# Conditioned mixer block with convolution, bidirectional recurrence and gated feed-forward network

A Trainium2 kernel in Tile, and a series of changes to it. Each change is traced through the code, then its result is given.

The kernel normalises 512 token rows and 256 context rows, applies scale and shift columns computed from the conditioning vectors, and runs two branches: a 31-tap gated convolution and a bidirectional gated linear recurrence. Each operand of the `mm3` matmuls is split into a high and a low F32R part, and `mm3` accumulates three products in PSUM. The weights of these matmuls follow one list built by `queue`: `dma_to` loads them, and `cvt_to` converts them ahead of use, most of them into the four `whi` and `wlo` slots, with a copy on `S` and a subtraction on `G`. The branches are projected, added to the residual, and passed through a feed-forward part whose 3x3 depthwise convolution runs on `V` except for its centre tap, while `fill` interleaves the 31-tap convolution with the recurrence. Data dependencies and the release of tile slots order the engines, and under `tc.manual_schedule()` each engine takes its instructions in the written order.

## The inputs

The reference program's inputs, by name, type and shape:

~~~text
x: float32 [1, 512, 1024]
c: float32 [1, 1024]
ctx: float32 [1, 256, 1024]
c_ctx: float32 [1024]
w_ada: float32 [1, 1024, 6144]
b_ada: float32 [1, 6144]
g_pre_mix: float32 [1, 1024]
g_post_mix: float32 [1, 1024]
g_pre_ffn: float32 [1, 1024]
g_post_ffn: float32 [1, 1024]
w_in: float32 [1, 1024, 6144]
dw_conv: float32 [1, 31, 1024]
ln_conv_g: float32 [1, 1024]
ln_conv_b: float32 [1, 1024]
w_proj_conv: float32 [1, 1024, 1024]
lru_conv_w: float32 [1, 4, 1024]
lru_conv_b: float32 [1, 1024]
w_rgate: float32 [1, 2, 16, 64, 64]
b_rgate: float32 [1, 2, 1024]
w_igate: float32 [1, 2, 16, 64, 64]
b_igate: float32 [1, 2, 1024]
lru_lambda: float32 [1, 2, 1024]
w_proj_lru: float32 [1, 1024, 1024]
w_out: float32 [1, 1024, 1024]
w_up: float32 [1, 1024, 5120]
dw_ffn: float32 [1, 3, 3, 5120]
w_down: float32 [1, 2560, 1024]
~~~

## The kernel

This version passes the check below.

~~~python
from contextlib import ExitStack
import concourse.bass as bass
import concourse.tile as tile
from concourse import mybir
from concourse._compat import with_exitstack
from concourse.masks import make_identity
F32 = mybir.dt.float32
F32R = mybir.dt.float32r
AF = mybir.ActivationFunctionType
ALU = mybir.AluOpType
PSUM = bass.MemoryType.PSUM
D = 1024
NB = 8
T = 512
TC = 256
TA = T + TC
FW = 20
GW = 64
GH = T // GW
EPS = 1e-6
_COLS = [("b_ada", 48), ("g_pre_mix", 8), ("g_pre_ffn", 8),
         ("ln_g", 8), ("ln_b", 8), ("lru_b", 8), ("b_r", 16), ("b_i", 16), ("lam", 16), ("c", 8), ("c_ctx", 8),
         ("lru_w", 32), ("dw31", 248), ("dw9", 360)]
_OFF = {}
_n = 0
for _name, _w in _COLS:
    _OFF[_name] = (_n, _w)
    _n += _w
NP = _n
@with_exitstack
def backbone_kernel(es: ExitStack, tc: tile.TileContext, x, ctxt, par, rows, wadq, wada, win, wgate, wpc, wpl, wout,
                    wup, wdn, out):
    nc = tc.nc
    V, S, G, PE = nc.vector, nc.scalar, nc.gpsimd, nc.tensor
    es.enter_context(tc.manual_schedule())
    const = es.enter_context(tc.tile_pool(name="const", bufs=1))
    ring = es.enter_context(tc.tile_pool(name="ring", bufs=1))
    tmp = es.enter_context(tc.tile_pool(name="tmp", bufs=4))
    st = es.enter_context(tc.tile_pool(name="st", bufs=4))
    pa = es.enter_context(tc.tile_pool(name="pa", bufs=1))
    pd = es.enter_context(tc.tile_pool(name="pd", bufs=1))
    es_g = ExitStack()
    pg = es_g.enter_context(tc.tile_pool(name="pg", bufs=1))
    ps_cv = es.enter_context(tc.tile_pool(name="ps_cv", bufs=2, space=PSUM))
    ps_mm = es.enter_context(tc.tile_pool(name="ps_mm", bufs=2, space=PSUM))
    P = const.tile([128, NP], F32, name="P")
    nc.sync.dma_start(out=P, in_=par)
    def col(name, i=0, n=None):
        o, w = _OFF[name]
        return P[:, o + i:o + (w if n is None else i + n)]
    idn = const.tile([128, 128], F32, name="idn")
    make_identity(nc, idn)
    ones = const.tile([128, 128], F32, name="ones")
    G.memset(ones, 1.0)
    mones = const.tile([128, 128], F32, name="mones")
    G.memset(mones, 1.0 / D)
    def flat(t):
        return t.rearrange("p a b -> p (a b)") if len(t.shape) == 3 else t
    def mm2(name):
        return ps_mm.tile([128, 1024], F32, tag="mm2", name=name)
    def mm1(name):
        return ps_mm.tile([128, 512], F32, tag="mm1", name=name)
    turn = [0]
    def mm_any(name):
        turn[0] += 1
        return mm1(name) if turn[0] % 2 else mm2(name)[:, 0:512]
    def cv_tile(name):
        return ps_cv.tile([128, 512], F32, tag="cv", name=name)
    def t_tile(name):
        return tmp.tile([128, 512], F32, tag="t", name=name)
    seq, index, raws, ready, pos = [], {}, {}, {}, {"dma": 0, "cvt": 0}
    def queue(key, src, shape, dst=None, raw=False):
        index[key] = len(seq)
        seq.append((src, shape, dst, raw))
    def dma_to(i):
        while pos["dma"] < min(len(seq), i + 1):
            n = pos["dma"]
            src, shape, _, _ = seq[n]
            if n < 5:
                raws[n] = pq.tile([128] + shape, F32, tag="wa", bufs=10, name="raw")
            else:
                raws[n] = ring.tile([128] + shape, F32, tag="raw", bufs=3, name="raw")
            nc.sync.dma_start(out=raws[n], in_=src)
            pos["dma"] += 1
    def cvt_to(i):
        while pos["cvt"] < min(len(seq), i + 1):
            n = pos["cvt"]
            dma_to(n)
            _, shape, dst, raw = seq[n]
            if raw:
                ready[n] = raws.pop(n)
            else:
                if dst is None:
                    hl = (ring.tile([128] + shape, F32R, tag="whi", bufs=4, name="whi"),
                          ring.tile([128] + shape, F32R, tag="wlo", bufs=4, name="wlo"))
                else:
                    hl = dst()
                t = raws.pop(n)
                S.activation(out=flat(hl[0]), in_=flat(t), func=AF.Copy)
                G.tensor_sub(flat(hl[1]), flat(t), flat(hl[0]))
                ready[n] = hl
            pos["cvt"] += 1
    def W(key, look=2, ahead=2):
        i = index[key]
        cvt_to(i + look)
        dma_to(i + look + ahead)
        return ready[i]
    def mm3(o, lh, ll, rh, rl, first, last):
        PE.matmul(o, lh, rh, start=first, stop=False)
        PE.matmul(o, lh, rl, start=False, stop=False)
        PE.matmul(o, ll, rh, start=False, stop=last)
    def split(src, hi, lo):
        S.activation(out=hi, in_=src, func=AF.Copy)
        V.tensor_sub(lo, src, hi)
    def block(ps, w, rh, rl, ks=range(NB)):
        hi, lo = w
        for k in ks:
            mm3(ps, hi[:, k, :], lo[:, k, :], rh[:, k, :], rl[:, k, :], k == 0, k == NB - 1)
    def rstd_of(ss, name):
        sd = st.tile([128, 1], F32, tag="sd", name="sd" + name)
        S.activation(out=sd, in_=ss, func=AF.Sqrt, scale=1.0 / D, bias=EPS)
        r = st.tile([128, 1], F32, tag="rs", name="rs" + name)
        V.reciprocal(r, sd)
        return r
    es_r = ExitStack()
    ph = es_r.enter_context(tc.tile_pool(name="ph", bufs=1, side="right", reuse_waits="tile"))
    es_q = ExitStack()
    pq = es_q.enter_context(tc.tile_pool(name="pq", bufs=1, side="right", reuse_waits="tile"))
    xs = pg.tile([128, 4, D], F32, tag="g", name="xs")
    xnT = pd.tile([128, NB, T], F32, tag="d", name="xnT")
    Ahi = pa.tile([128, NB, T], F32R, name="Ahi")
    Alo = pa.tile([128, NB, T], F32R, name="Alo")
    chi = ph.tile([128, NB, TC], F32R, name="chi")
    clo = ph.tile([128, NB, TC], F32R, name="clo")
    xcT = pq.tile([128, NB, TC], F32, name="xcT")
    w0h = ph.tile([128, NB, 128], F32R, name="w0h")
    w0l = ph.tile([128, NB, 128], F32R, name="w0l")
    wb = [NB, 128]
    queue(("xr", 0), win[16], wb)
    queue(("g", 0), win[8], wb)
    queue(("v", 0), win[0], wb)
    queue(("g", 1), win[9], wb)
    queue(("v", 1), win[1], wb, lambda: (w0h, w0l))
    for b in range(1, NB):
        queue(("xr", b), win[16 + b], wb)
        queue(("gate", b - 1), wgate[b - 1], [4, 128])
        if b + 1 < NB:
            queue(("g", b + 1), win[9 + b], wb)
            queue(("v", b + 1), win[1 + b], wb)
    for b in range(NB):
        queue(("gt", b), win[24 + b], wb)
        if b == 0:
            queue(("gate", 7), wgate[7], [4, 128])
    for b in range(NB):
        queue(("gb", b), win[40 + b], wb)
        queue(("yb", b), wpl[b], wb)
    ada_n = [(m, k) for m in (2, 4, 3, 5) for k in range(NB)]
    for b in range(NB):
        queue(("ga", b), win[32 + b], wb)
    for b in range(NB):
        queue(("ya", b), wpc[b], wb)
        for m, k in ada_n[16 + b:17 + b]:
            queue(("wa", m, k), wada[m - 2, :, k, :], [D], raw=True)
        if 1 < b:
            queue(("wo", b - 2), wout[128 * b - 256:128 * b - 128, :], [D], lambda b=b: wo_dst(b - 2))
    for k in (6, 7):
        queue(("wo", k), wout[128 * k:128 * k + 128, :], [D], lambda k=k: wo_dst(k))
    for i in range(FW):
        for s in range(2):
            queue(("up", i, s), wup[i + FW * (1 - s)], wb, (lambda s=s: up_dst(s)) if i == 2 else None)
        if i == 3 or i >= 4 and i % 2 == 0:
            j = 0 if i == 3 else (i - 2) // 2
            queue(("dn", j), wdn[0, j], [2, 512])
    queue(("dn", 9), wdn[0, 9], [2, 512])
    def norm_a(src_rows, slot, junk):
        nc.sync.dma_start(out=slot, in_=src_rows)
        ss = st.tile([128, 1], F32, tag="ss", name="ss")
        S.activation(out=junk, in_=slot, func=AF.Square, accum_out=ss)
        r = rstd_of(ss, "x")
        V.tensor_scalar(out=slot, in0=slot, scalar1=r, scalar2=None, op0=ALU.mult)
    def norm_b(slot, dst):
        for h in range(2):
            ps = cv_tile("tp_ps")
            for k in range(4):
                PE.transpose(ps[:, 128 * k:128 * k + 128], slot[:, 512 * h + 128 * k:512 * h + 128 * k + 128], idn)
            V.tensor_copy(dst[:, 4 * h:4 * h + 4, :], ps.rearrange("p (k t) -> p k t", k=4))
    sT = const.tile([128, NB, 32], F32, name="sT")
    G.memset(sT, 0.0)
    for v, nm in ((0, "c"), (1, "c_ctx")):
        S.activation(out=sT[:, :, v:v + 1], in_=col(nm).unsqueeze(2), func=AF.Silu)
    sp = t_tile("sp")
    e, w, z2, y = (sp[:, 16 * i:16 * i + 16] for i in range(4))
    shalf = const.tile([128, 16], F32, name="shalf")
    nshalf = const.tile([128, 16], F32, name="nshalf")
    lam = col("lam")
    S.activation(out=e, in_=lam, func=AF.Abs)
    S.activation(out=e, in_=e, func=AF.Exp, scale=-1.0)
    V.tensor_scalar(out=w, in0=e, scalar1=2.0, scalar2=None, op0=ALU.add)
    V.reciprocal(w, w)
    V.tensor_mul(w, w, e)
    V.tensor_mul(z2, w, w)
    terms = [1.0 / (2 * i + 1) for i in range(9)]
    V.tensor_scalar(out=y, in0=z2, scalar1=terms[8], scalar2=terms[7], op0=ALU.mult, op1=ALU.add)
    for i in range(6, -1, -1):
        V.tensor_mul(y, y, z2)
        V.tensor_scalar(out=y, in0=y, scalar1=terms[i], scalar2=None, op0=ALU.add)
    V.tensor_mul(y, y, w)
    V.tensor_scalar(out=e, in0=lam, scalar1=-1.0, scalar2=0.0, op0=ALU.mult, op1=ALU.max)
    V.scalar_tensor_tensor(out=y, in0=y, scalar=2.0, in1=e, op0=ALU.mult, op1=ALU.add)
    V.tensor_scalar(out=shalf, in0=y, scalar1=4.0, scalar2=None, op0=ALU.mult)
    V.tensor_scalar(out=nshalf, in0=y, scalar1=-4.0, scalar2=None, op0=ALU.mult)
    hbr = const.tile([128, 16], F32, name="hbr")
    hbi = const.tile([128, 16], F32, name="hbi")
    V.tensor_scalar(out=hbr, in0=col("b_r"), scalar1=0.5, scalar2=None, op0=ALU.mult)
    V.tensor_scalar(out=hbi, in0=col("b_i"), scalar1=0.5, scalar2=None, op0=ALU.mult)
    V.tensor_scalar(out=col("dw31"), in0=col("dw31"), scalar1=0.5, scalar2=None, op0=ALU.mult)
    for t in range(5):
        if t < 4:
            norm_a(x[128 * t:128 * t + 128, :], xs[:, t, :], flat(Alo[:, 2 * t:2 * t + 2, :]))
        if t:
            norm_b(xs[:, t - 1, :], xnT[:, :, 128 * t - 128:128 * t])
    adl = const.tile([128, 48], F32, name="adl")
    adc = const.tile([128, 16], F32, name="adc")
    gsl = const.tile([128, 8], F32, name="gsl")
    gsc = const.tile([128, 8], F32, name="gsc")
    wq = {}
    def ada_load(q):
        for k2 in range(4):
            wq[q, k2] = pq.tile([128, 2, 512], F32, tag="wa", bufs=10, name="wa")
            nc.sync.dma_start(out=wq[q, k2], in_=wadq[q, :, 2 * k2:2 * k2 + 2, :])
    def ada_q(q):
        big = cv_tile("ada_ps")
        acc = big[:, 0:128]
        for k2 in range(4):
            w = wq[q, k2]
            for k in range(2):
                for j in range(4):
                    PE.matmul(acc[32 * j:32 * j + 32, :], sT[:, 2 * k2 + k, :], w[:, k, 128 * j:128 * j + 128],
                              start=k2 == 0 and k == 0, stop=k2 == 3 and k == 1)
        R = t_tile("R")
        V.tensor_copy(R[:, 0:128], acc)
        tp = big[:, 128:256]
        PE.transpose(tp, R[:, 0:128], idn)
        tv = tp.rearrange("p (m j v) -> p m j v", m=2, j=2)
        for v, dst, gs in ((0, adl, gsl), (1, adc, gsc)):
            V.tensor_add(dst[:, 0:16].rearrange("p (m b) -> p m b", m=2)[:, :, 2 * q:2 * q + 2], tv[:, :, :, v],
                         col("b_ada", 0, 16).rearrange("p (m b) -> p m b", m=2)[:, :, 2 * q:2 * q + 2])
            V.scalar_tensor_tensor(out=gs[:, 2 * q:2 * q + 2], in0=dst[:, 8 + 2 * q:10 + 2 * q], scalar=1.0,
                                   in1=col("g_pre_mix", 2 * q, 2), op0=ALU.add, op1=ALU.mult)
            if v == 0:
                hs = []
                for k in (2 * q, 2 * q + 1):
                    h = t_tile("h")
                    V.tensor_scalar(out=h, in0=xnT[:, k, :], scalar1=gsl[:, k:k + 1], scalar2=adl[:, k:k + 1],
                                    op0=ALU.mult, op1=ALU.add)
                    hs.append(h)
                for k, h in zip((2 * q, 2 * q + 1), hs):
                    split(h, Ahi[:, k, :], Alo[:, k, :])
    psA, psC = mm2("xr_ps"), mm2("vg_ps")
    psB = [mm1("g_ps"), mm1("v_ps")]
    first = [(("xr", 0), psA[:, 0:512]), (("g", 0), psB[0]), (("v", 0), psB[1]),
             (("g", 1), psC[:, 512:1024]), (("v", 1), psC[:, 0:512])]
    def firsts(bl, qs):
        for q in qs:
            for n in bl:
                key, ps = first[n]
                block(ps, ready[index[key]], Ahi, Alo, (2 * q, 2 * q + 1))
    ada_load(0)
    dma_to(1)
    ada_load(1)
    dma_to(4)
    ada_load(2)
    ada_load(3)
    cvt_to(1)
    ada_q(0)
    firsts((0, 1), (0,))
    ada_q(1)
    cvt_to(4)
    firsts((0, 1), (1,))
    firsts((2, 3, 4), (0, 1))
    ada_q(2)
    for t in range(2):
        norm_a(ctxt[128 * t:128 * t + 128, :], xs[:, t, :], flat(clo[:, 4 * t:4 * t + 4, :]))
    dma_to(7)
    firsts(range(5), (2,))
    ada_q(3)
    for t in range(2):
        norm_b(xs[:, t, :], xcT[:, :, 128 * t:128 * t + 128])
    firsts(range(5), (3,))
    for k in range(0, NB, 2):
        h = t_tile("h").rearrange("p (a t) -> p a t", a=2)
        for a in range(2):
            V.tensor_scalar(out=h[:, a, :], in0=xcT[:, k + a, :], scalar1=gsc[:, k + a:k + a + 1],
                            scalar2=adc[:, k + a:k + a + 1], op0=ALU.mult, op1=ALU.add)
        split(h, chi[:, k:k + 2, :], clo[:, k:k + 2, :])
    es_q.close()
    pl = es_r.enter_context(tc.tile_pool(name="pl", bufs=2, side="right", reuse_waits="tile"))
    xrp = []
    for i in range(2):
        t = ph.tile([128, 773], F32, name=f"xrp{i}")
        G.memset(t, 0.0)
        xrp.append(t)
    rec = pd.tile([128, NB, T], F32, tag="d", name="rec")
    glu = pg.tile([128, NB, T + 30], F32, tag="g", name="glu")
    G.memset(glu[:, :, 0:15], 0.0)
    G.memset(glu[:, :, T + 15:T + 30], 0.0)
    n_glu = [0]
    lacc = [None]
    def conv31():
        for b0 in range(0, NB, 2):
            while n_glu[0] < b0 + 2:
                yield False
            cv = {}
            for b in (b0, b0 + 1):
                cv[b] = cv_tile("cv31")
                V.tensor_scalar(out=cv[b], in0=glu[:, b, 15:15 + T], scalar1=col("dw31", 31 * b + 15, 1), scalar2=None,
                                op0=ALU.mult)
                yield True
            for k in [i for i in range(1, 31) if i != 15] + [0]:
                for b in (b0, b0 + 1):
                    V.scalar_tensor_tensor(out=cv[b] if k else glu[:, b, 0:T], in0=glu[:, b, k:k + T],
                                           scalar=col("dw31", 31 * b + k, 1), in1=cv[b], op0=ALU.mult, op1=ALU.add)
                    yield True
            if b0 == 2:
                lacc[0] = st.tile([128, T], F32, tag="lnacc", bufs=1, name="lnsum")
                G.tensor_add(lacc[0], glu[:, 0, 0:T], glu[:, 1, 0:T])
            elif b0:
                ln_add(b0 - 2)
        ln_add(NB - 2)
    def ln_add(b0):
        for b in (b0, b0 + 1):
            G.tensor_add(lacc[0], lacc[0], glu[:, b, 0:T])
    filler = conv31()
    def fill(n):
        for _ in range(n):
            if not next(filler, False):
                return
    xcs, lru = {}, {}
    def xr_post(b, ps):
        pad = xrp[b % 2]
        S.activation(out=pad[:, 1:1 + T], in_=ps[:, 0:T], func=AF.Copy)
        S.activation(out=pad[:, 515:515 + TC], in_=ps[:, T:TA], func=AF.Copy)
        lw = [col("lru_w", 4 * b + k, 1) for k in range(4)]
        xw = pl.tile([128, 770], F32, tag="xw", bufs=1, name="xw")
        S.activation(out=xw, in_=pad[:, 0:770], func=AF.Identity, scale=lw[0], bias=col("lru_b", b, 1))
        for k in (1, 2):
            V.scalar_tensor_tensor(out=xw, in0=pad[:, k:k + 770], scalar=lw[k], in1=xw, op0=ALU.mult, op1=ALU.add)
            fill(1)
        xc = pl.tile([128, TA], F32, tag="xc", name="xc")
        V.scalar_tensor_tensor(out=xc[:, 0:T], in0=pad[:, 3:3 + T], scalar=lw[3], in1=xw[:, 0:T],
                               op0=ALU.mult, op1=ALU.add)
        V.scalar_tensor_tensor(out=xc[:, T:TA], in0=pad[:, 517:517 + TC], scalar=lw[3], in1=xw[:, 514:770],
                               op0=ALU.mult, op1=ALU.add)
        xcs[b] = xc
    def xc_split(b):
        xh = pl.tile([128, TA], F32R, tag="xh", bufs=1, name="xh")
        xl = pl.tile([128, TA], F32R, tag="xl", bufs=1, name="xl")
        split(xcs[b], xh, xl)
        xcs[b] = (xcs[b], xh, xl)
    def gates(b, d):
        _, xh, xl = xcs[b]
        gh, gl = ready[index["gate", b]]
        for q in range(2):
            ps = mm2("gate_ps")
            for a0, a1 in ((0, T), (T, TA)):
                mm3(ps[:, a0:a1], gh[:, 2 * d + q, :], gl[:, 2 * d + q, :], xh[:, a0:a1], xl[:, a0:a1], True, True)
            lru[b, d, q] = ps
    def gates_act(b, d):
        i = 8 * d + b
        for q in range(2):
            t = pl.tile([128, TA], F32, tag=f"tg{q}", name=f"tg{q}")
            S.activation(out=t, in_=lru[b, d, q][:, 0:TA], func=AF.Tanh, scale=0.5, bias=(hbr, hbi)[q][:, i:i + 1])
            lru[b, d, q] = t
        tr, ti = lru[b, d, 0], lru[b, d, 1]
        a = pl.tile([128, TA], F32, tag="a", name="a")
        S.activation(out=a, in_=tr, func=AF.Exp, scale=nshalf[:, i:i + 1], bias=nshalf[:, i:i + 1])
        S.activation(out=tr, in_=tr, func=AF.Tanh, scale=shalf[:, i:i + 1], bias=shalf[:, i:i + 1])
        e2 = pl.tile([128, TA], F32, tag="e2", name="e2")
        G.tensor_mul(e2, a, a)
        lru[b, d] = (a, e2)
    def gates_dve(b, d):
        tr, ti = lru[b, d, 0], lru[b, d, 1]
        a, e2 = lru[b, d]
        V.scalar_tensor_tensor(out=ti, in0=ti, scalar=1.0, in1=xcs[b][0], op0=ALU.add, op1=ALU.mult)
        fill(1)
        V.scalar_tensor_tensor(out=e2, in0=e2, scalar=1.0, in1=tr, op0=ALU.add, op1=ALU.mult)
    def scans_act(b):
        for d in range(2):
            e2 = lru[b, d][1]
            S.activation(out=e2, in_=e2, func=AF.Sqrt, scale=0.25)
    def scans(b):
        u = []
        for d in range(2):
            V.tensor_mul(lru[b, d, 1], lru[b, d, 1], lru[b, d][1])
            u.append(lru[b, d, 1])
        av = [lru[b, d][0] for d in range(2)]
        hf, hb = lru[b, 0, 0], lru[b, 1, 0]
        V.tensor_tensor_scan(hf[:, T:TA], av[0][:, T:TA], u[0][:, T:TA], 0.0, ALU.mult, ALU.add)
        V.tensor_tensor_scan(hb[:, TA - 1::-1], av[1][:, TA - 1::-1], u[1][:, TA - 1::-1], 0.0, ALU.mult, ALU.add)
        V.tensor_tensor_scan(rec[:, b, :], av[0][:, 0:T], u[0][:, 0:T], hf[:, TA - 1:TA], ALU.mult, ALU.add)
        G.tensor_add(rec[:, b, :], rec[:, b, :], hb[:, 0:T])
    def gate_act(ps):
        t = t_tile("tg")
        S.activation(out=t, in_=ps, func=AF.Tanh, scale=0.5)
        return t
    def gate_mul(t, ps, dst):
        V.scalar_tensor_tensor(out=dst, in0=t, scalar=1.0, in1=ps, op0=ALU.add, op1=ALU.mult)
    def glu_mul(t, ps, b):
        gate_mul(t, ps, glu[:, b, 15:15 + T])
        n_glu[0] = b + 1
    tb, tcc = gate_act(psB[0]), gate_act(psC[:, 512:1024])
    block(psA[:, T:TA], W(("xr", 0), 5, 2), chi, clo)
    glu_mul(tb, psB[1], 0)
    glu_mul(tcc, psC[:, 0:512], 1)
    xr_post(0, psA)
    xc_split(0)
    pend = None
    for b in range(1, NB):
        ps = mm2("xr_ps")
        w = W(("xr", b))
        block(ps[:, 0:T], w, Ahi, Alo)
        if b >= 2:
            scans_act(b - 2)
        block(ps[:, T:TA], w, chi, clo)
        if pend is not None:
            glu_mul(*pend)
            pend = None
        if b >= 2:
            scans(b - 2)
        fill(4)
        W(("gate", b - 1))
        gates(b - 1, 0)
        xr_post(b, ps)
        gates_act(b - 1, 0)
        if b + 1 < NB:
            psg = mm1("g_ps")
            block(psg, W(("g", b + 1)), Ahi, Alo)
            tg = gate_act(psg)
        gates(b - 1, 1)
        gates_dve(b - 1, 0)
        gates_act(b - 1, 1)
        xc_split(b)
        fill(2)
        if b + 1 < NB:
            psv = mm1("v_ps")
            block(psv, W(("v", b + 1)), Ahi, Alo)
            pend = (tg, psv, b + 1)
        gates_dve(b - 1, 1)
        fill(4)
    gts = {}
    def gt_block(b):
        ps = mm_any("gt_ps")
        block(ps, W(("gt", b)), Ahi, Alo)
        gts[b] = ps
    def gt_post(b):
        t = t_tile("ge")
        S.activation(out=t, in_=gts[b], func=AF.Gelu_apprx_tanh)
        V.tensor_mul(t, t, rec[:, b, :])
        split(t, rgh[:, b, :], rgl[:, b, :])
    scans_act(NB - 2)
    scans(NB - 2)
    gt_block(0)
    fill(4)
    W(("gate", 7))
    gates(7, 0)
    gates_act(7, 0)
    gates(7, 1)
    gates_act(7, 1)
    gates_dve(7, 0)
    gates_dve(7, 1)
    scans_act(7)
    gt_block(1)
    fill(2)
    scans(7)
    es_r.close()
    es_o = ExitStack()
    pw1 = es_o.enter_context(tc.tile_pool(name="pw1", bufs=1, side="right", reuse_waits="tile"))
    es_s = ExitStack()
    prs = es_s.enter_context(tc.tile_pool(name="prs", bufs=1, side="right", reuse_waits="tile"))
    psa = es_s.enter_context(tc.tile_pool(name="psa", bufs=1, side="right", reuse_waits="tile"))
    rgh = prs.tile([128, NB, T], F32R, tag="h", name="rgh")
    rgl = prs.tile([128, NB, T], F32R, tag="l", name="rgl")
    gt_post(0)
    for b in range(2, NB):
        gt_block(b)
        gt_post(b - 1)
        fill(6)
    yb = None
    for b in range(NB):
        psg, ps = mm_any("gb_ps"), mm_any("yb_ps")
        block(psg, W(("gb", b)), Ahi, Alo)
        if b == 0:
            gt_post(NB - 1)
            yb = pd.tile([128, NB, T], F32, tag="d", name="yb")
        fill(7)
        t = gate_act(psg)
        block(ps, W(("yb", b)), rgh, rgl)
        gate_mul(t, ps, yb[:, b, :])
        fill(7)
    fill(1000)
    acc, fin = {}, {}
    def ada_step(i, pool=None):
        m, k = ada_n[i]
        w = ready.pop(index["wa", m, k])
        s = sT[:, k, 0:1]
        for n in range(2):
            wn = w[:, 512 * n:512 * n + 512]
            if k == 0:
                acc[n] = pool.tile([128, 512], F32, tag=f"acc{n}", bufs=1, name="acc") if pool else cv_tile("ada_acc")
                V.tensor_scalar(out=acc[n], in0=wn, scalar1=s, scalar2=None, op0=ALU.mult)
            else:
                if k == NB - 1:
                    fin[m, n] = t_tile("ada_fin")
                V.scalar_tensor_tensor(out=fin[m, n] if k == NB - 1 else acc[n], in0=wn, scalar=s, in1=acc[n],
                                       op0=ALU.mult, op1=ALU.add)
    def ada_rows(m, dst):
        i = 0 if m == 2 else 2
        for n in range(2):
            ns = slice(512 * n, 512 * n + 512)
            ps = cv_tile("ada_row")
            PE.matmul(ps, ones, fin[m, n], start=True, stop=True)
            t = t_tile("ada_b")
            nc.sync.dma_start(out=t, in_=rows[i, ns].partition_broadcast(128))
            V.tensor_add(dst[:, ns], ps, t)
            t = t_tile("ada_g")
            nc.sync.dma_start(out=t, in_=rows[i + 1, ns].partition_broadcast(128))
            V.tensor_mul(dst[:, ns], dst[:, ns], t)
    def ada_cols(m):
        big = cv_tile("ada_cp")
        for j in range(4):
            PE.matmul(big[32 * j:32 * j + 32, 0:256], ones[:, 0:32],
                      fin[m, j // 2][:, 256 * (j % 2):256 * (j % 2) + 256], start=True, stop=True)
        R = t_tile("R2")
        V.tensor_copy(R[:, 0:256], big[:, 0:256])
        tp = big[:, 256:512]
        for q in range(2):
            PE.transpose(tp[:, 128 * q:128 * q + 128], R[:, 128 * q:128 * q + 128], idn)
        V.tensor_add(adl[:, 8 * m:8 * m + 8].rearrange("p (j q) -> p j q", q=2),
                     tp.rearrange("p (q j v) -> p j q v", q=2, j=4)[:, :, :, 0],
                     col("b_ada", 8 * m, 8).rearrange("p (j q) -> p j q", q=2))
    def ada_dma(i):
        m, k = ada_n[i]
        if m == 5:
            t = px.tile([128, D], F32, tag="wa", name="wa")
        else:
            t = pw1.tile([128, D], F32, tag=f"wo{i % 6 // 2}{'hl'[i % 2]}", name="wa")
        nc.sync.dma_start(out=t, in_=wada[m - 2, :, k, :])
        index["wa", m, k] = ("wa", i)
        ready["wa", i] = t
    gs2 = const.tile([128, 8], F32, name="gs2")
    ggb = pw1.tile([128, D], F32, name="ggb")
    ggb2 = const.tile([128, D], F32, name="ggb2")
    sa = psa.tile([128, NB, T], F32, name="sa")
    sq2 = [None, None]
    def ga_block(b):
        ps = mm_any("ga_ps")
        block(ps, W(("ga", b)), Ahi, Alo)
        S.activation(out=sa[:, b, :], in_=ps, func=AF.Tanh, scale=0.5)
    for i in range(6):
        ada_dma(i)
    ga_block(0)
    mean = cv_tile("mean")
    PE.matmul(mean, mones, lacc[0], start=True, stop=True)
    for b in range(NB):
        u = glu[:, b, 0:T]
        V.tensor_sub(u, u, mean)
        if b == 0:
            t = st.tile([128, T], F32, tag="lnacc", bufs=1, name="lnsq")
        else:
            t = ggb[:, 0:T] if b == 1 else t_tile("sq")
        S.activation(out=t, in_=u, func=AF.Square)
        if b < 2:
            sq2[b] = t
        elif b % 2:
            G.tensor_add(sq2[1], sq2[1], t)
        else:
            V.tensor_add(sq2[0], sq2[0], t)
        if b == 3:
            ga_block(1)
    ga_block(2)
    var = cv_tile("var")
    for i in range(2):
        PE.matmul(var, mones, sq2[i], start=i == 0, stop=i == 1)
    rl = st.tile([128, T], F32, tag="lnacc", bufs=1, name="lnrstd")
    S.activation(out=rl, in_=var, func=AF.Sqrt, bias=EPS)
    V.reciprocal(rl, rl)
    slh = prs.tile([128, NB, T], F32R, tag="h", name="slh")
    sll = prs.tile([128, NB, T], F32R, tag="l", name="sll")
    n_ada = 0
    for b in range(NB):
        u = glu[:, b, 0:T]
        V.tensor_mul(u, u, rl)
        S.activation(out=u, in_=u, func=AF.Silu, scale=col("ln_g", b, 1), bias=col("ln_b", b, 1))
        if b:
            u = glu[:, b - 1, 0:T]
            split(u, slh[:, b - 1, :], sll[:, b - 1, :])
        if b in (3, 7):
            ga_block(3 + b // 4)
            for _ in range(2):
                ada_step(n_ada)
                n_ada += 1
                ada_dma(n_ada + 5)
    u = glu[:, NB - 1, 0:T]
    split(u, slh[:, NB - 1, :], sll[:, NB - 1, :])
    for b in (5, 6, 7):
        ga_block(b)
        for _ in range(4):
            ada_step(n_ada)
            n_ada += 1
            if n_ada + 5 < 16:
                ada_dma(n_ada + 5)
            if n_ada == 8:
                ada_rows(2, ggb)
    ada_cols(4)
    V.scalar_tensor_tensor(out=gs2, in0=adl[:, 32:40], scalar=1.0, in1=col("g_pre_ffn"), op0=ALU.add, op1=ALU.mult)
    wog = pg.tile([128, 4, D], F32R, tag="g", name="wog")
    def wo_dst(k):
        if k < 3:
            return (pw1.tile([128, D], F32R, tag=f"wo{k}h", name=f"wo{k}h"),
                    pw1.tile([128, D], F32R, tag=f"wo{k}l", name=f"wo{k}l"))
        if k < 5:
            return wog[:, 2 * k - 6, :], wog[:, 2 * k - 5, :]
        if k < 6:
            return (ring.tile([128, D], F32R, tag="whi", bufs=4, name="whi"),
                    ring.tile([128, D], F32R, tag="wlo", bufs=4, name="wlo"))
        return pw2.tile([128, D], F32R, name=f"wo{k}h"), pw2.tile([128, D], F32R, name=f"wo{k}l")
    def up_dst(s):
        return (wog[:, 2 * s, :].rearrange("p (a b) -> p a b", a=NB),
                wog[:, 2 * s + 1, :].rearrange("p (a b) -> p a b", a=NB))
    def ya_post(b, ps):
        t = t_tile("mm")
        V.scalar_tensor_tensor(out=t, in0=sa[:, b, :], scalar=1.0, in1=ps, op0=ALU.add, op1=ALU.mult)
        V.tensor_add(t, t, yb[:, b, :])
        split(t, Ahi[:, b, :], Alo[:, b, :])
    for b in range(NB):
        ps = mm_any("ya_ps")
        block(ps, W(("ya", b), 4 if b < 6 else 5 if b < 7 else 1, 1), slh, sll)
        ada_step(n_ada)
        n_ada += 1
        ya_post(b, ps)
    ada_cols(3)
    es_s.close()
    es_2 = ExitStack()
    pw2 = es_2.enter_context(tc.tile_pool(name="pw2", bufs=1, side="right", reuse_waits="tile"))
    px = es_2.enter_context(tc.tile_pool(name="px", bufs=2, side="right", reuse_waits="tile"))
    cvt_to(index["wo", 7])
    x2 = pd.tile([128, 4, D], F32, tag="d", name="x2")
    nc.sync.dma_start(out=x2, in_=x.rearrange("(t p) d -> p t d", p=128))
    xns = {}
    def proj(t):
        sl = slice(128 * t, 128 * t + 128)
        ps = mm2("y_ps")
        for k in range(NB):
            wh, wl = ready[index["wo", k]]
            for n in range(2):
                ns = slice(512 * n, 512 * n + 512)
                mm3(ps[:, ns], Ahi[:, k, sl], Alo[:, k, sl], wh[:, ns], wl[:, ns], k == 0, k == NB - 1)
        return ps
    def norm2(t, ps):
        jk = px.tile([128, D], F32, tag="jk", bufs=1, name="jk")
        xw = px.tile([128, D], F32, tag="xw", name="xw2")
        ss = st.tile([128, 1], F32, tag="ss", name="ssy")
        S.activation(out=jk, in_=ps, func=AF.Square, scale=0.5, accum_out=ss)
        V.scalar_tensor_tensor(out=xw, in0=ps, scalar=0.5, in1=ggb, op0=ALU.mult, op1=ALU.mult)
        r = rstd_of(ss, "y")
        V.scalar_tensor_tensor(out=x2[:, t, :], in0=xw, scalar=r, in1=x2[:, t, :], op0=ALU.mult, op1=ALU.add)
        ss = st.tile([128, 1], F32, tag="ss", name="ssx2")
        S.activation(out=jk, in_=x2[:, t, :], func=AF.Square, accum_out=ss)
        r = rstd_of(ss, "h")
        V.tensor_scalar(out=xw, in0=x2[:, t, :], scalar1=r, scalar2=None, op0=ALU.mult)
        xns[t] = xw
    def h2(t):
        sl = slice(128 * t, 128 * t + 128)
        for h in range(2):
            hf = px.tile([128, 4, 128], F32, tag="hf", name="hf")
            tp = cv_tile("h2_ps")
            for k in range(4):
                PE.transpose(tp[:, 128 * k:128 * k + 128], xns[t][:, 512 * h + 128 * k:512 * h + 128 * k + 128], idn)
            for k in range(4):
                b = 4 * h + k
                if h:
                    S.activation(out=hf[:, k, :], in_=tp[:, 128 * k:128 * k + 128], func=AF.Identity,
                                 scale=gs2[:, b:b + 1], bias=adl[:, 24 + b:25 + b])
                else:
                    V.tensor_scalar(out=hf[:, k, :], in0=tp[:, 128 * k:128 * k + 128], scalar1=gs2[:, b:b + 1],
                                    scalar2=adl[:, 24 + b:25 + b], op0=ALU.mult, op1=ALU.add)
            hv.append((hf, 4 * h, sl))
        for hf, k, sl in hv:
            split(hf, Ahi[:, k:k + 4, sl], Alo[:, k:k + 4, sl])
        hv.clear()
    hv = []
    n_ada = 24
    ada_dma(24)
    ada_dma(25)
    for t in range(4):
        ps = proj(t)
        if t:
            cvt_to(index["up", 0, 0] + t - 1)
            dma_to(index["up", 0, 0] + t + 2)
        norm2(t, ps)
        for _ in range(2):
            ada_step(n_ada, px)
            n_ada += 1
            if n_ada + 1 < 32:
                ada_dma(n_ada + 1)
        if t:
            h2(t - 1)
    ups = {}
    lo_t, hi_t = slice(0, 256), slice(256, 512)
    for i in range(3):
        ps = None if i == 0 else mm2("up_ps")
        if i == 1:
            ada_rows(5, ggb2)
        if i == 2:
            h2(3)
        for s in range(2):
            ups[i, s] = mm1("up_ps") if i == 0 else ps[:, 512 * s:512 * s + 512]
            block(ups[i, s][:, 0:256], W(("up", i, s), 3 - s if i < 1 else 1), Ahi[:, :, lo_t], Alo[:, :, lo_t])
    es_2.close()
    es_o.close()
    pz = es.enter_context(tc.tile_pool(name="pz", bufs=1, side="right", reuse_waits="tile"))
    zall = pz.tile([128, 4, GH + 2, GW + 2], F32, tag="z", name="zall")
    G.memset(zall, 0.0)
    zp = [zall[:, i] for i in range(4)]
    def down(i, w, dst, tbs, first, last):
        hi, lo = w
        for t in tbs:
            sl = slice(128 * t, 128 * t + 128)
            mm3(dst[t], ach[:, i, sl], acl[:, i, sl], hi[:, i % 2, :], lo[:, i % 2, :], first, last)
    def down1(i):
        down(i, W(("dn", i // 2)), dn, range(4), i == 0, i == FW - 1)
    zz, cc, fo = {}, {}, {}
    def up_post(i, s, ps):
        z = zp[(2 * i + s) % 4]
        S.activation(out=z[:, 1:1 + GH, 1:1 + GW], in_=ps.rearrange("p (r c) -> p r c", c=GW), func=AF.Copy)
        c = pz.tile([128, GH, GW], F32, tag="cc", bufs=2, name="cc")
        S.activation(out=c, in_=ps.rearrange("p (r c) -> p r c", c=GW), func=AF.Copy,
                     scale=col("dw9", 9 * (i + FW * (1 - s)) + 4, 1))
        zz[i, s], cc[i, s] = z, c
    def act_silu(i):
        S.activation(out=fo[i, 0], in_=fo[i, 0], func=AF.Silu)
    def act_mul(i):
        V.tensor_mul(fo[i, 0], fo[i, 0], fo[i, 1])
        S.activation(out=ach[:, i, :], in_=fo[i, 0], func=AF.Copy)
    def act_lo(i):
        V.tensor_sub(acl[:, i, :], fo[i, 0], ach[:, i, :])
    def conv9(i, hooks):
        cv = [cv_tile("cv9").rearrange("p (r c) -> p r c", c=GW) for _ in range(2)]
        for n, k in enumerate((0, 1, 2, 3, 5, 6, 7, 8)):
            for s in range(2):
                o = cv[s]
                if n == 7:
                    fo[i, s] = t_tile("fo")
                    o = fo[i, s].rearrange("p (r c) -> p r c", c=GW)
                V.scalar_tensor_tensor(out=o, in0=zz[i, s][:, k // 3:k // 3 + GH, k % 3:k % 3 + GW],
                                       scalar=col("dw9", 9 * (i + FW * (1 - s)) + k, 1),
                                       in1=cc[i, s] if n == 0 else cv[s], op0=ALU.mult, op1=ALU.add)
            if n in hooks:
                hooks[n]()
    for i in range(3):
        for s in range(2):
            block(ups[i, s][:, 256:512], ready[index["up", i, s]], Ahi[:, :, hi_t], Alo[:, :, hi_t])
            if i < 2:
                cvt_to(index["up", 3, 0] + 2 * i + s)
                up_post(i, s, ups[i, s])
    es_g.close()
    pact = es.enter_context(tc.tile_pool(name="pact", bufs=1, side="right", reuse_waits="tile"))
    ach = pact.tile([128, FW, T], F32R, name="ach")
    acl = pact.tile([128, FW, T], F32R, name="acl")
    conv9(0, {})
    for i in range(1, FW):
        if i == 1:
            for s in range(2):
                up_post(2, s, ups[2, s])
        if i == 3:
            dna, dnb = mm2("dna"), mm2("dnb")
            dn = [dna[:, 0:512], dna[:, 512:1024], dnb[:, 0:512], dnb[:, 512:1024]]
        if i >= 3:
            for s in range(2):
                ps = mm1("up_ps")
                block(ps, W(("up", i, s)), Ahi, Alo)
                up_post(i, s, ps)
        act_silu(i - 1)
        conv9(i, {1: lambda: act_mul(i - 1), 3: lambda: act_lo(i - 1)})
        if i >= 3:
            if i == 3:
                down1(0)
            down1(i - 2)
    act_silu(FW - 1)
    act_mul(FW - 1)
    act_lo(FW - 1)
    down1(FW - 2)
    down1(FW - 1)
    w2 = pz.tile([128, 4, 512], F32R, tag="z", name="w2")
    def w2_dst(j):
        if 2 <= j <= 5:
            o = 2 * (j - 2)
            return Ahi[:, o:o + 2, :], Alo[:, o:o + 2, :]
        return w2[:, 0:2, :], w2[:, 2:4, :]
    for j in range(10):
        queue(("d2", j), wdn[1, j], [2, 512], (lambda j=j: w2_dst(j)) if 2 <= j <= 6 else None)
    for j in range(2):
        queue(("d2", j + 10), wdn[1, j], [2, 512])
    d2 = [mm1("d2a") for _ in range(2)] + [cv_tile("d2b") for _ in range(2)]
    def final(t):
        ss = st.tile([128, 2], F32, tag="ss2", name="ssf")
        for n, ps in enumerate((dn[t], d2[t])):
            jk = t_tile("jk")
            S.activation(out=jk, in_=ps, func=AF.Square, accum_out=ss[:, n:n + 1])
        s1 = st.tile([128, 1], F32, tag="ss", name="ssum")
        V.tensor_add(s1, ss[:, 0:1], ss[:, 1:2])
        r = rstd_of(s1, "f")
        for n, ps in enumerate((dn[t], d2[t])):
            ns = slice(512 * n, 512 * n + 512)
            o = t_tile("o")
            V.scalar_tensor_tensor(out=o, in0=ps, scalar=r, in1=ggb2[:, ns], op0=ALU.mult, op1=ALU.mult)
            V.tensor_add(o, o, x2[:, t, ns])
            nc.sync.dma_start(out=out[128 * t:128 * t + 128, ns], in_=o)
    for j in range(10):
        w = W(("d2", j), 3)
        for i in (2 * j, 2 * j + 1):
            down(i, w, d2, range(3), i == 0, i == FW - 1)
    cvt_to(len(seq))
    order = list(range(2, 12))
    for n, j in enumerate(order):
        for i in (2 * j % FW, 2 * j % FW + 1):
            down(i, ready[index["d2", j]], d2, (3,), n == 0 and i % 2 == 0, n == 9 and i % 2 == 1)
    for t in range(4):
        final(t)
def _layout(inp):
    import numpy as np
    g = {k: np.asarray(v) for k, v in inp.items()}
    def vec(a):
        return a.reshape(-1, 128).T
    def taps(a):
        k = a.shape[0]
        return a.reshape(k, -1, 128).transpose(2, 1, 0).reshape(128, -1)
    def blocks(w):
        n = w.shape[1] // 128
        return w.reshape(NB, 128, n, 128).transpose(2, 1, 0, 3)
    src = {"b_ada": vec(g["b_ada"][0]), "g_pre_mix": vec(g["g_pre_mix"][0]), "g_pre_ffn": vec(g["g_pre_ffn"][0]), "ln_g": vec(g["ln_conv_g"][0]),
           "ln_b": vec(g["ln_conv_b"][0]), "lru_b": vec(g["lru_conv_b"][0]), "b_r": vec(g["b_rgate"][0].reshape(-1)),
           "b_i": vec(g["b_igate"][0].reshape(-1)), "lam": vec(g["lru_lambda"][0].reshape(-1)), "c": vec(g["c"][0]),
           "c_ctx": vec(g["c_ctx"]), "lru_w": taps(g["lru_conv_w"][0]), "dw31": taps(g["dw_conv"][0]),
           "dw9": taps(g["dw_ffn"][0].reshape(9, -1))}
    par = np.concatenate([src[n] for n, _ in _COLS], axis=1)
    a6 = g["w_ada"][0].reshape(NB, 128, 6, 4, 2, 128)
    wadq = a6[:, :, 0:2].transpose(3, 1, 0, 2, 4, 5).reshape(4, 128, NB, 512)
    wada = g["w_ada"][0].reshape(NB, 128, 6, D).transpose(2, 1, 0, 3)[2:]
    b6 = g["b_ada"][0].reshape(6, D)
    rows = np.stack([b6[2], g["g_post_mix"][0], b6[5], g["g_post_ffn"][0]])
    wg = np.zeros((8, 128, 4, 128), a6.dtype)
    for q, w in enumerate((g["w_rgate"][0], g["w_igate"][0])):
        for d in range(2):
            for h in range(16):
                o = 64 * (h % 2)
                wg[h // 2, o:o + 64, 2 * d + q, o:o + 64] = w[d, h]
    wdn = g["w_down"][0].reshape(10, 2, 128, 2, 512).transpose(3, 0, 2, 1, 4)
    res = {"x": g["x"][0], "ctxt": g["ctx"][0], "par": par, "rows": rows, "wadq": wadq, "wada": wada,
           "win": blocks(g["w_in"][0]), "wgate": wg, "wpc": blocks(g["w_proj_conv"][0]),
           "wpl": blocks(g["w_proj_lru"][0]), "wout": g["w_out"][0], "wup": blocks(g["w_up"][0]), "wdn": wdn}
    return {k: np.ascontiguousarray(v) for k, v in res.items()}
_OUTS = [((T, D), "float32")]
def kernel(**inputs):
    import numpy as _np
    import concourse.bacc as _bacc
    import concourse.tile as _tile
    from concourse import mybir as _mybir
    from concourse.bass_utils import run_bass_kernel_spmd as _run
    nc = _bacc.Bacc("TRN2", target_bir_lowering=False, num_devices=1)
    arrays, args = {}, []
    for name, a in _layout(inputs).items():
        arrays[f"in_{name}_dram"] = a
        args.append(nc.dram_tensor(f"in_{name}_dram", a.shape, _mybir.dt.from_np(a.dtype), kind="ExternalInput").ap())
    for i, (shape, dtype) in enumerate(_OUTS):
        dt = _mybir.dt.from_np(_np.dtype(dtype))
        args.append(nc.dram_tensor(f"out_{i}_dram", shape, dt, kind="ExternalOutput").ap())
    with _tile.TileContext(nc) as tc:
        backbone_kernel(tc, *args)
    r = _run(nc, [arrays], core_ids=[0])
    return r.results[0]["out_0_dram"].reshape(1, T, D)
~~~

## The check

Each version is built for the chip and then run in the instruction-level simulator with its race detector on. The run must end, and the outputs must be finite and agree with the reference within bounds. A version can fail by a data race (a PSUM bank conflict among them), a semaphore race, a deadlock, NaN or inf, wrong values, a read of memory that it has not written, or a refusal by the build. The simulator fills memory that was never written with NaN and refuses most reads of bytes that still belong to an earlier tile. Tile gives a tile its slot at its first write; tiles of one tag take their slots in the order in which the code first writes them, while other ready work may be reordered; a deadlock over slots is found when the kernel is built.

## Change 1, to the kernel above

~~~diff
--- before.py
+++ after.py
@@ -149,7 +149,7 @@
             queue(("v", b + 1), win[1 + b], wb)
     for b in range(NB):
         queue(("gt", b), win[24 + b], wb)
-        if b == 0:
+        if b == 2:
             queue(("gate", 7), wgate[7], [4, 128])
     for b in range(NB):
         queue(("gb", b), win[40 + b], wb)
@@ -228,8 +228,9 @@
         for k2 in range(4):
             wq[q, k2] = pq.tile([128, 2, 512], F32, tag="wa", bufs=10, name="wa")
             nc.sync.dma_start(out=wq[q, k2], in_=wadq[q, :, 2 * k2:2 * k2 + 2, :])
-    def ada_q(q):
-        big = cv_tile("ada_ps")
+    adp = {}
+    def ada_mm(q):
+        adp[q] = big = cv_tile("ada_ps")
         acc = big[:, 0:128]
         for k2 in range(4):
             w = wq[q, k2]
@@ -237,8 +238,10 @@
                 for j in range(4):
                     PE.matmul(acc[32 * j:32 * j + 32, :], sT[:, 2 * k2 + k, :], w[:, k, 128 * j:128 * j + 128],
                               start=k2 == 0 and k == 0, stop=k2 == 3 and k == 1)
-        R = t_tile("R")
-        V.tensor_copy(R[:, 0:128], acc)
+        adp[q] = big, t_tile("R")
+        V.tensor_copy(adp[q][1][:, 0:128], acc)
+    def ada_h(q):
+        big, R = adp[q]
         tp = big[:, 128:256]
         PE.transpose(tp, R[:, 0:128], idn)
         tv = tp.rearrange("p (m j v) -> p m j v", m=2, j=2)
@@ -256,6 +259,19 @@
                     hs.append(h)
                 for k, h in zip((2 * q, 2 * q + 1), hs):
                     split(h, Ahi[:, k, :], Alo[:, k, :])
+    glu = pg.tile([128, NB, T + 30], F32, tag="g", name="glu")
+    G.memset(glu[:, :, 0:15], 0.0)
+    G.memset(glu[:, :, T + 15:T + 30], 0.0)
+    n_glu = [0]
+    def gate_act(ps):
+        t = t_tile("tg")
+        S.activation(out=t, in_=ps, func=AF.Tanh, scale=0.5)
+        return t
+    def gate_mul(t, ps, dst):
+        V.scalar_tensor_tensor(out=dst, in0=t, scalar=1.0, in1=ps, op0=ALU.add, op1=ALU.mult)
+    def glu_mul(t, ps, b):
+        gate_mul(t, ps, glu[:, b, 15:15 + T])
+        n_glu[0] = b + 1
     psA, psC = mm2("xr_ps"), mm2("vg_ps")
     psB = [mm1("g_ps"), mm1("v_ps")]
     first = [(("xr", 0), psA[:, 0:512]), (("g", 0), psB[0]), (("v", 0), psB[1]),
@@ -271,22 +287,35 @@
     dma_to(4)
     ada_load(2)
     ada_load(3)
+    dma_to(7)
     cvt_to(1)
-    ada_q(0)
+    ada_mm(0)
+    ada_h(0)
     firsts((0, 1), (0,))
-    ada_q(1)
     cvt_to(4)
+    ada_mm(1)
+    ada_h(1)
+    firsts((2, 3, 4), (0,))
     firsts((0, 1), (1,))
-    firsts((2, 3, 4), (0, 1))
-    ada_q(2)
+    ada_mm(2)
+    firsts((2,), (1,))
+    ada_h(2)
+    firsts((3, 4), (1,))
+    ada_mm(3)
+    firsts((0, 1), (2,))
+    ada_h(3)
+    xc_tok = [pq.tile([128, D], F32, tag="wa", bufs=10, name="xc_tok") for _ in range(2)]
     for t in range(2):
-        norm_a(ctxt[128 * t:128 * t + 128, :], xs[:, t, :], flat(clo[:, 4 * t:4 * t + 4, :]))
-    dma_to(7)
-    firsts(range(5), (2,))
-    ada_q(3)
+        norm_a(ctxt[128 * t:128 * t + 128, :], xc_tok[t], flat(clo[:, 4 * t:4 * t + 4, :]))
+    firsts((2, 3, 4), (2,))
+    firsts(range(5), (3,))
+    tb, tcc = gate_act(psB[0]), gate_act(psC[:, 512:1024])
+    glu_mul(tb, psB[1], 0)
+    glu_mul(tcc, psC[:, 0:512], 1)
     for t in range(2):
-        norm_b(xs[:, t, :], xcT[:, :, 128 * t:128 * t + 128])
-    firsts(range(5), (3,))
+        norm_b(xc_tok[t], xcT[:, :, 128 * t:128 * t + 128])
+    ps1 = mm2("xr_ps")
+    block(ps1[:, 0:T], W(("xr", 1), 0, 2), Ahi, Alo)
     for k in range(0, NB, 2):
         h = t_tile("h").rearrange("p (a t) -> p a t", a=2)
         for a in range(2):
@@ -300,11 +329,6 @@
         t = ph.tile([128, 773], F32, name=f"xrp{i}")
         G.memset(t, 0.0)
         xrp.append(t)
-    rec = pd.tile([128, NB, T], F32, tag="d", name="rec")
-    glu = pg.tile([128, NB, T + 30], F32, tag="g", name="glu")
-    G.memset(glu[:, :, 0:15], 0.0)
-    G.memset(glu[:, :, T + 15:T + 30], 0.0)
-    n_glu = [0]
     lacc = [None]
     def conv31():
         for b0 in range(0, NB, 2):
@@ -330,6 +354,7 @@
     def ln_add(b0):
         for b in (b0, b0 + 1):
             G.tensor_add(lacc[0], lacc[0], glu[:, b, 0:T])
+    rec = pd.tile([128, NB, T], F32, tag="d", name="rec")
     filler = conv31()
     def fill(n):
         for _ in range(n):
@@ -399,26 +424,17 @@
         V.tensor_tensor_scan(hb[:, TA - 1::-1], av[1][:, TA - 1::-1], u[1][:, TA - 1::-1], 0.0, ALU.mult, ALU.add)
         V.tensor_tensor_scan(rec[:, b, :], av[0][:, 0:T], u[0][:, 0:T], hf[:, TA - 1:TA], ALU.mult, ALU.add)
         G.tensor_add(rec[:, b, :], rec[:, b, :], hb[:, 0:T])
-    def gate_act(ps):
-        t = t_tile("tg")
-        S.activation(out=t, in_=ps, func=AF.Tanh, scale=0.5)
-        return t
-    def gate_mul(t, ps, dst):
-        V.scalar_tensor_tensor(out=dst, in0=t, scalar=1.0, in1=ps, op0=ALU.add, op1=ALU.mult)
-    def glu_mul(t, ps, b):
-        gate_mul(t, ps, glu[:, b, 15:15 + T])
-        n_glu[0] = b + 1
-    tb, tcc = gate_act(psB[0]), gate_act(psC[:, 512:1024])
     block(psA[:, T:TA], W(("xr", 0), 5, 2), chi, clo)
-    glu_mul(tb, psB[1], 0)
-    glu_mul(tcc, psC[:, 0:512], 1)
     xr_post(0, psA)
     xc_split(0)
     pend = None
     for b in range(1, NB):
-        ps = mm2("xr_ps")
         w = W(("xr", b))
-        block(ps[:, 0:T], w, Ahi, Alo)
+        if b == 1:
+            ps = ps1
+        else:
+            ps = mm2("xr_ps")
+            block(ps[:, 0:T], w, Ahi, Alo)
         if b >= 2:
             scans_act(b - 2)
         block(ps[:, T:TA], w, chi, clo)
~~~

The change splits `ada_q` into `ada_mm` and `ada_h`, reorders the opening, starts `ps1` and `glu` earlier, and queues `("gate", 7)` after the third `gt` block. Two things are to be checked: whether `ps1` can take an `mm2` slot while `psA` is still in use, and whether the look-ahead of `W(("gate", 7))` fits the four `whi` and `wlo` slots.

`ps_mm` has two slots of tag `mm2`, taken by `psA` and `psC`. Both halves of `psC` are read by `gate_act(psC[:, 512:1024])` and `glu_mul(tcc, psC[:, 0:512], 1)`, written before the first matmul into `ps1`. The product's target `glu` gets the slot of `xs`, free because the context rows now go to `xc_tok`. So `ps1` takes the slot of `psC`, and `psA` keeps its own.

The list now holds gt 0, 1, 2, gate 7, gt 3, gt 4 as entries 31 to 36. `W(("gate", 7))` calls `cvt_to(36)`. `gt_block(0)` frees one pair for gt 3; the copy for gt 4 then needs a fifth `whi`, with gt 1, gt 2, gate 7 and gt 3 unread.

That copy precedes `gates_act(7, 0)` on `S`. `gates(7, 0)` fills both `mm2` slots, and `gates(7, 1)` needs one that only those Tanh reads release. The Trainium skill's page "PSUM — Partial Sum Buffer" makes ScalarE strict FIFO and matmuls program-ordered. Gate 7 stays held until `gates(7, 1)` and gt 1 until `gt_block(1)` behind it, so the copy waits on itself.

Verdict: it deadlocks.

Result: the version deadlocked.

~~~text
DeadlockException: Deadlock detected!
Tile whi_2204 (needed by I-2206, InstActivation from kernel.py::99) is waiting for a slot of tag 'whi' (without tag= or offset=, a tile's tag is its name) of pool 'ring' (bufs=4); all of that tag's slots are held by whi_2072, whi_2160, whi_2194, whi_2198.
Tile gate_ps_2235 (needed by I-2236, InstMatmult from kernel.py::109) is waiting for a slot of tag 'mm2' of pool 'ps_mm' (bufs=2); all of that tag's slots are held by gate_ps_2212, gate_ps_2219.
Tile raw_2358 (needed by I-2359, InstDMACopy from kernel.py::83) is waiting for a slot of tag 'raw' (without tag= or offset=, a tile's tag is its name) of pool 'ring' (bufs=3); all of that tag's slots are held by raw_2202, raw_2208, raw_2210.
If the tiles on a line above must be live at the same time, raise bufs= for their tag or give some of them another tag.
[cut]
~~~

## Change 2, to the kernel above

~~~diff
--- before.py
+++ after.py
@@ -391,7 +391,7 @@
     def scans(b):
         u = []
         for d in range(2):
-            V.tensor_mul(lru[b, d, 1], lru[b, d, 1], lru[b, d][1])
+            (V, G)[d].tensor_mul(lru[b, d, 1], lru[b, d, 1], lru[b, d][1])
             u.append(lru[b, d, 1])
         av = [lru[b, d][0] for d in range(2)]
         hf, hb = lru[b, 0, 0], lru[b, 1, 0]
~~~

The change moves the second direction's product in `scans`, the one for `d` equal to 1, from `V` to `G`. Two things are to be checked: whether both operands of that `tensor_mul` lie in memory that `G` can access, and whether the reversed `tensor_tensor_scan` into `hb` waits for `G` without a cycle among the in-order engine queues.

`lru[b, 1, 1]` is the `tg1` tile that `gates_act` fills by Tanh from `gate_ps`, and `lru[b, 1][1]` is the `e2` tile. Both are `[128, TA]` F32 tiles of pool `pl`, which is opened without `space=PSUM`. The Trainium skill's page "PSUM — Partial Sum Buffer" bars GpSimd from PSUM, and this product touches none: both operands lie in SBUF.

The product waits for `gates_dve` on `V`, which wrote `tg1`, and for the Sqrt of `scans_act` on `S`, which wrote `e2`. The scan into `hb` then waits for `G`, and `G.tensor_add(rec[:, b, :], ...)` waits for that scan.

In front of the product on `G` stand `G.tensor_mul(e2, a, a)`, the `rec` sums of earlier blocks and the subtractions of `cvt_to`. With a look-ahead of 2, at most four converted entries are unread, counting a gate entry kept for its second direction, so each `wlo` slot comes from a matmul already written. The two `e2` slots of the previous block are freed by its own `scans`. One wait in the loop points to later code: the second `gate_ps` of `gates(b - 1, 0)` needs the `mm2` slot that the copies of `xr_post(b, ps)` on `S` release, and those copies wait for matmuls already written. In each iteration `scans(b - 2)` stands before that `gates(b - 1, 0)`, so the product and all that it waits for rest on earlier code, and no cycle forms.

Verdict: it passes the check.

Result: the version passed the check.

## Change 3, to the kernel above

~~~diff
--- before.py
+++ after.py
@@ -149,7 +149,7 @@
             queue(("v", b + 1), win[1 + b], wb)
     for b in range(NB):
         queue(("gt", b), win[24 + b], wb)
-        if b == 0:
+        if b == 2:
             queue(("gate", 7), wgate[7], [4, 128])
     for b in range(NB):
         queue(("gb", b), win[40 + b], wb)
@@ -188,6 +188,85 @@
     G.memset(sT, 0.0)
     for v, nm in ((0, "c"), (1, "c_ctx")):
         S.activation(out=sT[:, :, v:v + 1], in_=col(nm).unsqueeze(2), func=AF.Silu)
+    for t in range(5):
+        if t < 4:
+            norm_a(x[128 * t:128 * t + 128, :], xs[:, t, :], flat(Alo[:, 2 * t:2 * t + 2, :]))
+        if t:
+            norm_b(xs[:, t - 1, :], xnT[:, :, 128 * t - 128:128 * t])
+    adl = const.tile([128, 48], F32, name="adl")
+    adc = const.tile([128, 16], F32, name="adc")
+    gsl = const.tile([128, 8], F32, name="gsl")
+    gsc = const.tile([128, 8], F32, name="gsc")
+    wq = {}
+    def ada_load(q):
+        for k2 in range(4):
+            wq[q, k2] = pq.tile([128, 2, 512], F32, tag="wa", bufs=10, name="wa")
+            nc.sync.dma_start(out=wq[q, k2], in_=wadq[q, :, 2 * k2:2 * k2 + 2, :])
+    adp = {}
+    def ada_mm(q):
+        adp[q] = big = cv_tile("ada_ps")
+        acc = big[:, 0:128]
+        for k2 in range(4):
+            w = wq[q, k2]
+            for k in range(2):
+                for j in range(4):
+                    PE.matmul(acc[32 * j:32 * j + 32, :], sT[:, 2 * k2 + k, :], w[:, k, 128 * j:128 * j + 128],
+                              start=k2 == 0 and k == 0, stop=k2 == 3 and k == 1)
+        adp[q] = big, t_tile("R")
+        V.tensor_copy(adp[q][1][:, 0:128], acc)
+    def ada_h(q):
+        big, R = adp[q]
+        tp = big[:, 128:256]
+        PE.transpose(tp, R[:, 0:128], idn)
+        tv = tp.rearrange("p (m j v) -> p m j v", m=2, j=2)
+        for v, dst, gs in ((0, adl, gsl), (1, adc, gsc)):
+            V.tensor_add(dst[:, 0:16].rearrange("p (m b) -> p m b", m=2)[:, :, 2 * q:2 * q + 2], tv[:, :, :, v],
+                         col("b_ada", 0, 16).rearrange("p (m b) -> p m b", m=2)[:, :, 2 * q:2 * q + 2])
+            V.scalar_tensor_tensor(out=gs[:, 2 * q:2 * q + 2], in0=dst[:, 8 + 2 * q:10 + 2 * q], scalar=1.0,
+                                   in1=col("g_pre_mix", 2 * q, 2), op0=ALU.add, op1=ALU.mult)
+            if v == 0:
+                hs = []
+                for k in (2 * q, 2 * q + 1):
+                    h = t_tile("h")
+                    V.tensor_scalar(out=h, in0=xnT[:, k, :], scalar1=gsl[:, k:k + 1], scalar2=adl[:, k:k + 1],
+                                    op0=ALU.mult, op1=ALU.add)
+                    hs.append(h)
+                for k, h in zip((2 * q, 2 * q + 1), hs):
+                    split(h, Ahi[:, k, :], Alo[:, k, :])
+    glu = pg.tile([128, NB, T + 30], F32, tag="g", name="glu")
+    G.memset(glu[:, :, 0:15], 0.0)
+    G.memset(glu[:, :, T + 15:T + 30], 0.0)
+    n_glu = [0]
+    def gate_act(ps):
+        t = t_tile("tg")
+        S.activation(out=t, in_=ps, func=AF.Tanh, scale=0.5)
+        return t
+    def gate_mul(t, ps, dst):
+        V.scalar_tensor_tensor(out=dst, in0=t, scalar=1.0, in1=ps, op0=ALU.add, op1=ALU.mult)
+    def glu_mul(t, ps, b):
+        gate_mul(t, ps, glu[:, b, 15:15 + T])
+        n_glu[0] = b + 1
+    psA, psC = mm2("xr_ps"), mm2("vg_ps")
+    psB = [mm1("g_ps"), mm1("v_ps")]
+    first = [(("xr", 0), psA[:, 0:512]), (("g", 0), psB[0]), (("v", 0), psB[1]),
+             (("g", 1), psC[:, 512:1024]), (("v", 1), psC[:, 0:512])]
+    def firsts(bl, qs):
+        for q in qs:
+            for n in bl:
+                key, ps = first[n]
+                block(ps, ready[index[key]], Ahi, Alo, (2 * q, 2 * q + 1))
+    ada_load(0)
+    dma_to(1)
+    ada_load(1)
+    dma_to(4)
+    ada_load(2)
+    ada_load(3)
+    dma_to(7)
+    cvt_to(1)
+    ada_mm(0)
+    ada_h(0)
+    firsts((0, 1), (0,))
+    cvt_to(4)
     sp = t_tile("sp")
     e, w, z2, y = (sp[:, 16 * i:16 * i + 16] for i in range(4))
     shalf = const.tile([128, 16], F32, name="shalf")
~~~

The change inserts norm, `ada_mm`/`ada_h`, `glu` and first-block code ahead of `sp`, keeps the original code below, and queues `("gate", 7)` after the third `gt` block. Two things are to be checked: whether `W(("gate", 7))` converts ahead within the `whi` and `wlo` slots, and whether the early `glu` memsets can get the tag `"g"` slot given every remaining access to `xs`.

`("gate", 7)` becomes entry 34, behind gt 0, 1 and 2. `W(("gate", 7))` calls `cvt_to(36)`, and gt 4 needs a fifth `whi` beside gt 1, gt 2, gate 7 and gt 3, whose readers wait, through the two `mm2` slots, for Tanh reads queued behind that copy on `S`. This is a fault, but it lies after the recurrence loop; the other place stands in the opening code and is met first.

Pool `pg` has one slot of tag `"g"`, held by `xs`. `G.memset(glu[:, :, 0:15], 0.0)` needs `xs` released, yet the kept loop below calls `norm_a` on `xs` again. At `t` equal to 0 its Square writes `Alo[:, 0:2, :]`, which `firsts((0, 1), (0,))` reads.

There the third matmul for `k` 0 needs the low half from `G.tensor_sub` in `cvt_to(1)`, and the `k` 1 matmuls follow it. That subtraction is written after the memset, and GpSimdE is strict FIFO (the Trainium skill, "PSUM — Partial Sum Buffer"). Memset waits for `xs`, `xs` for Square, Square for matmuls, matmuls for the subtraction, and the subtraction for the memset.

Verdict: it deadlocks.

Result: the version deadlocked.

~~~text
DeadlockException: Deadlock detected!
Tile glu_198 (needed by I-199, InstMemset from kernel.py::237) is waiting for a slot of tag 'g' of pool 'pg' (bufs=1); all of that tag's slots are held by xs_101.
Tile wa_463 (needed by I-464, InstDMACopy from kernel.py::309) is waiting for a slot of tag 'wa' (without tag= or offset=, a tile's tag is its name) of pool 'pq' (bufs=10); all of that tag's slots are held by raw_213, raw_215, raw_225, raw_227, raw_229, wa_453, wa_455, wa_457, wa_459, wa_461.
If the tiles on a line above must be live at the same time, raise bufs= for their tag or give some of them another tag.
  line 957, in kernel: with _tile.TileContext(nc) as tc:
~~~
